# A change to a kernel

A Trainium2 kernel in raw Bass. Each change is traced through the code before it is run; then its result is given, and at the end why.

## The inputs

From the reference program:

~~~python
D_MODEL = 1024
BATCH = 1
SEQ = 256
DEPTH = 1
N_ATTN_HEADS = 8
ATTN_HEAD_DIM = 64
ATTN_WIDTH = N_ATTN_HEADS * ATTN_HEAD_DIM
MOBA_BLOCK = 256
MOBA_TOPK = 3
Q_BLOCK = 128
GMLP_GROUPS = 8
GMLP_GROUP_DIM = 64
GMLP_WIDTH = GMLP_GROUPS * GMLP_GROUP_DIM
GMLP_CHUNK = 128
IN_SPLITS = (ATTN_WIDTH, 2 * ATTN_WIDTH, 3 * ATTN_WIDTH,
             3 * ATTN_WIDTH + GMLP_WIDTH, 3 * ATTN_WIDTH + 2 * GMLP_WIDTH,
             3 * ATTN_WIDTH + 2 * GMLP_WIDTH + D_MODEL)
IN_COLS = 3 * ATTN_WIDTH + 2 * GMLP_WIDTH + 2 * D_MODEL
PEER_HEADS = 8
PEER_N_KEYS = 128
PEER_N_EXPERTS = PEER_N_KEYS * PEER_N_KEYS
PEER_QUERY_DIM = 256
PEER_HALF = PEER_QUERY_DIM // 2
PEER_TOPK = 16
PEER_TOKEN_BLOCK = 128
ALPHA = float((2.0 * DEPTH) ** 0.25)
BETA = float((8.0 * DEPTH) ** -0.25)
LN_EPS = 1e-5
kernel_name = 'moba_gmlp_peer_deepnorm_adaln_block'
_drawn_inputs = setup_inputs
def setup_inputs(seed: int = 0) -> dict:
    key = jax.random.key(seed)
    ks = jax.random.split(key, 24)
    L, D = DEPTH, D_MODEL
    nrm = lambda k, shape, s: jax.random.normal(k, shape, jnp.float32) * s
    return {
        'x': nrm(ks[0], (BATCH, SEQ, D), 1.0),
        'c': nrm(ks[1], (BATCH, D), 1.0),
        'w_cond': nrm(ks[2], (L, D, 6 * D), 0.2 * D ** -0.5),
        'b_cond': nrm(ks[3], (L, 6 * D), 0.01),
        'w_in': nrm(ks[4], (L, D, IN_COLS), D ** -0.5),
        'w_attn_up': nrm(ks[5], (L, ATTN_WIDTH, D), ATTN_WIDTH ** -0.5),
        'w_gmlp_up': nrm(ks[6], (L, GMLP_WIDTH, D), GMLP_WIDTH ** -0.5),
        'w_out': nrm(ks[7], (L, D, D), BETA * D ** -0.5),
        'sgu_ln_g': 1.0 + nrm(ks[8], (L, GMLP_GROUPS, GMLP_GROUP_DIM), 0.02),
        'sgu_ln_b': nrm(ks[9], (L, GMLP_GROUPS, GMLP_GROUP_DIM), 0.02),
        'w_spatial': nrm(ks[10], (L, GMLP_GROUPS, GMLP_CHUNK, GMLP_CHUNK), 0.5 * GMLP_CHUNK ** -0.5),
        'b_spatial': 1.0 + nrm(ks[11], (L, GMLP_GROUPS, GMLP_CHUNK), 0.02),
        'ln1_g': 1.0 + nrm(ks[12], (L, D), 0.02),
        'ln1_b': nrm(ks[13], (L, D), 0.02),
        'w_peer_q': nrm(ks[14], (L, D, PEER_HEADS * PEER_QUERY_DIM), D ** -0.5),
        'peer_sub_keys': nrm(ks[15], (L, PEER_HEADS, 2, PEER_N_KEYS, PEER_HALF), PEER_HALF ** -0.5),
        'peer_u': nrm(ks[16], (L, PEER_N_EXPERTS, D), D ** -0.5),
        'peer_v': nrm(ks[17], (L, PEER_N_EXPERTS, D), BETA),
        'ln2_g': 1.0 + nrm(ks[18], (L, D), 0.02),
        'ln2_b': nrm(ks[19], (L, D), 0.02),
    }
def setup_inputs(seed=0):
    import zlib
    import numpy as np
    out = dict(_drawn_inputs(seed))
    spreads = {}
    factors = {'sgu_ln_g': 15.884,
     'sgu_ln_b': 17.181,
     'b_spatial': 3.417,
     'ln2_g': 24.55,
     'ln2_b': 23.992}
    for name, (base, spread) in spreads.items():
        noise = np.random.default_rng([zlib.crc32(name.encode()), seed]).standard_normal(out[name].shape)
        drawn = base * np.exp(spread * noise) if base else spread * noise
        out[name] = __import__('jax').numpy.asarray(drawn.astype(out[name].dtype))
    for name, factor in factors.items():
        out[name] = (out[name] * factor).astype(out[name].dtype)
    return out
~~~

## The kernel

This version passes the check below. Parts that the changes do not touch are left out, as marked.

~~~python
from contextlib import ExitStack
import concourse.bass as bass
from concourse import mybir
F32 = mybir.dt.float32
I32 = mybir.dt.int32
U32 = mybir.dt.uint32
ALU = mybir.AluOpType
ACT = mybir.ActivationFunctionType
AX_X = mybir.AxisListType.X
P = 128
SEQ = 256
D = 1024
TILES = SEQ // P
KC = D // P
HEADS = 8
HD = 64
WIDTH = HEADS * HD
WC = WIDTH // P
BLK = 512
SLOTS = 4
PAIRS = TILES * HEADS
NKEYS = 128
TOPK = 16
GROUP = 8
SHIFT, MASK = 4, TOPK - 1
ALPHA = 2.0 ** 0.25
# ... lines 27 to 39 stand in the diff
def build(nc, x, c, w_cond, b_cond, w_in, w_attn_up, w_gmlp_up, w_out, sgu_ln_g, sgu_ln_b,
          w_spatial, b_spatial, ln1_g, ln1_b, w_peer_q, peer_sub_keys, peer_u, peer_v, ln2_g, ln2_b, out):
    with ExitStack() as ctx:
        def sb(name, shape, dt=F32):
            return ctx.enter_context(nc.sbuf_tensor(name, shape, dt))
        def sem(name):
            return ctx.enter_context(nc.semaphore(name))
        x_sb = sb("x_sb", [P, TILES, D])
        h_sb = sb("h_sb", [P, TILES, D])
        hT = sb("hT", [P, KC, SEQ])
        wpq = sb("wpq", [P, HEADS * KC * 256])
        small = sb("small", [P, 3 * 1024])
        cond = sb("cond", [P, 4, D])
        ln1 = sb("ln1", [P, 2, D])
        ln2 = sb("ln2", [P, 2, D])
        keysT = sb("keysT", [P, 2 * HEADS, NKEYS])
        ring = sb("ring", [P, ROWS * D])
        ident = sb("ident", [P, P])
        ones = sb("ones", [P, P])
        zero_tile = sb("zero_tile", [P, P])
        c_col = sb("c_col", [P, 3, KC])
        mod1 = sb("mod1", [P, 2, KC])
        stats = sb("stats", [P, 8, 2, 6])
        moments = sb("moments", [P, 8, 2])
        std = sb("std", [P, 8, 2])
# ... lines 65 to 70 left out
        kT = wpq[:, 1024:2048].rearrange("p (c t) -> p c t", c=WC)
        v_sb = wpq[:, 2048:3072].rearrange("p (t n) -> p t n", t=TILES)
        negdist = wpq[:, 3072:3456]
        probs = wpq[:, 3456:4224].rearrange("p (a n) -> p a n", a=2)
# ... lines 75 to 89 stand in the diff
        gv_g = gv_flat.rearrange("p (g n) -> p g n", n=HD)
        attnT = small[:, 2048:3072].rearrange("p (c t) -> p c t", c=WC)
        spat_nat = small[:, 2048:3072].rearrange("p (g s) -> p g s", s=P)
# ... lines 93 to 97 left out
        q_tok = small[:, 1024:1280]
# ... lines 99 to 114 left out
        wts = small[:, 2854:2870].rearrange("p (a k) -> p a k", a=2)
# ... lines 116 to 119 left out
        u_ring = [row(UROW, e) for e in range(GROUP)]
        v_ring = [row(VROW, e) for e in range(GROUP)]
        def slot(b):
            return ring[:, SLOT[b] * KC * BLK:(SLOT[b] + 1) * KC * BLK]
        bank = [ctx.enter_context(nc.psum_tensor(f"bank{i}", [P, BLK], F32)) for i in range(8)]
        PIECE_BANKS = (0, 1)
        SCORE_BANKS = (2, 3)
        TURN_BANK, GATE_BANK, ATTN_BANK, COND_BANK = 4, 5, 6, 7
        UP_BANKS = ((0, 1, 4, 5), (4, 5, 2, 3))
        OUT_BANKS = ((2, 3), (4, 5))
        XT_BANKS, HT_BANKS = (2, 3, 4, 5), (6, 7)
        WT_BANKS = (2, 3, 4, 5, 6, 2)
        Q_BANK, QT_BANK = 0, 1
        ACC_BANKS = ((2, 3), (4, 5))
        x_in = sem("x_in")
        c_in = sem("c_in")
        bcond_in = [sem(f"bcond_in{i}") for i in range(2)]
# ... lines 137 to 144 stand in the diff
        u_in = [sem(f"u_in{i}") for i in range(GROUP)]
        v_in = [sem(f"v_in{i}") for i in range(GROUP)]
        out_stored = sem("out_stored")
        consts = sem("consts")
        spat_masked = sem("spat_masked")
# ... lines 150 to 156 stand in the diff
        cacc_ready = sem("cacc_ready")
        cond_sum = sem("cond_sum")
        cond_saved = sem("cond_saved")
        xT_ready = sem("xT_ready")
        mod1_ready = sem("mod1_ready")
        wT_ready = sem("wT_ready")
        wT_saved = sem("wT_saved")
        hT_saved_act = sem("hT_saved_act")
        hT_saved_dve = sem("hT_saved_dve")
# ... lines 166 to 180 left out
        gate_ready = sem("gate_ready")
        gate_saved = sem("gate_saved")
# ... lines 183 to 188 stand in the diff
        qT_ready = sem("qT_ready")
        qT_saved = sem("qT_saved")
# ... lines 191 to 196 left out
        dots_done = sem("dots_done")
        gelu_done = sem("gelu_done")
        wts_ready = sem("wts_ready")
        diag_ready = sem("diag_ready")
        v_used = sem("v_used")
        out_ready = sem("out_ready")
# ... lines 203 to 209 left out
        def _(sp):
# ... lines 211 to 217 left out
            sp.dma_start(x_sb[:], x[0].rearrange("(t p) d -> p t d", p=P)).then_inc(x_in, 16)
            for n, b in enumerate(STREAM):
                kind, i = b
                if n >= SLOTS:
# ... lines 222 to 227 stand in the diff
                        sp.wait_ge(up_ready, KC)
# ... lines 229 to 256 stand in the diff
            nc.gpsimd.memset(eps[:], EPS).then_inc(consts, 1)
            nc.gpsimd.memset(ident[:], 0.0).then_inc(consts, 1)
            nc.gpsimd.memset(zero_tile[:], 0.0).then_inc(consts, 1)
            nc.gpsimd.iota(iota_i[:, 0:P], pattern=[[1, P]], base=0, channel_multiplier=-1).then_inc(consts, 1)
            nc.gpsimd.iota(iota_i[:, P:3 * P], pattern=[[1, 2 * P]], base=-P, channel_multiplier=-1).then_inc(consts, 1)
            nc.gpsimd.iota(iota_i[:, 3 * P:3 * P + TOPK], pattern=[[1, TOPK]], base=0, channel_multiplier=0).then_inc(consts, 1)
# ... lines 263 to 265 left out
            nc.gpsimd.tensor_copy(negdist, iota_i[:, 0:3 * P]).then_inc(consts, 1)
            nc.gpsimd.tensor_copy(iota16[:], iota_i[:, 3 * P:3 * P + TOPK]).then_inc(consts, 1)
# ... lines 268 to 275 left out
            def gather_pair(i, a):
# ... lines 277 to 282 left out
                for g in range(2):
# ... lines 284 to 288 left out
                    for e in range(GROUP):
                        if e % 2 == 0:
                            hold(pool, pool_turn, v_used, GROUP * n + e + 2)
                        gather(peer_v, v_ring, e, first + e, v_in)
            with pool.Fori(0, PAIRS // 2) as i:
                gather_pair(i, 0)
                gather_pair(i, 1)
# ... lines 296 to 302 stand in the diff
                act.wait_ge(var_ready, n + 1)
                nc.scalar.activation(std[:, n, 0:1], moments[:, n, 1:2], ACT.Sqrt, bias=eps[:]).then_inc(std_ready, 1)
# ... lines 305 to 326 stand in the diff
                    nc.scalar.activation(hT[:, 4 * r:4 * r + 4, t * P:(t + 1) * P],
                                         bank[HT_BANKS[r]][:].rearrange("p (k n) -> p k n", n=P), ACT.Copy).then_inc(h2T_saved, 1)
            def piece(n):
                b, half = n // 2, n % 2
                act.wait_ge(piece_ready, n + 1)
                src = bank[PIECE_BANKS[n % 2]][:]
                two = slice(2 * half, 2 * half + 2)
                if b == IN_Q:
                    ins = nc.scalar.activation(qT[:, two, :].rearrange("p c t -> p (c t)"), src, ACT.Copy, scale=HD ** -0.5)
# ... lines 336 to 339 left out
                elif b == IN_GU:
                    ins = nc.scalar.activation(uT[:, two, :].rearrange("p c t -> p (c t)"), src, ACT.Gelu)
                elif b == IN_GV:
                    ins = nc.scalar.activation(gv[:, half, :], src, ACT.Gelu)
                else:
                    which = int(b >= IN_GG)
                    first = 4 * (b - (IN_GG if which else IN_GA)) + 2 * half
                    ins = nc.scalar.activation(gates_v[:, :, first:first + 2, which, :],
                                               src.rearrange("p (c t n) -> p t c n", c=2, t=TILES), ACT.Tanh, scale=0.5)
# ... lines 349 to 358 stand in the diff
            nc.scalar.activation(gst[:, 2, :], gst[:, 1, :], ACT.Sqrt, bias=eps[:], scale=1.0 / HD).then_inc(gstd_ready, 1)
            for j in range(HEADS + 2):
                if j < HEADS:
                    for t in range(TILES):
                        act.wait_ge(max_ready, 2 * j + t + 1)
                        cols = slice(0, P) if t == 0 else slice(P, 3 * P)
# ... lines 365 to 367 left out
                if 1 <= j <= HEADS:
# ... lines 369 to 371 left out
                    nc.scalar.activation(probsT[:, (j - 1) % 2, :], bank[TURN_BANK][:, 0:3 * P], ACT.Copy).then_inc(turned_saved, 1)
                if j >= 3 and j % 2 == 1:
                    m = (j - 3) // 2
                    act.wait_ge(attn_ready, 2 * m + 2)
# ... lines 376 to 383 stand in the diff
                nc.scalar.activation(sc, bank[QT_BANK][:, 256:512], ACT.Copy).then_inc(s_saved, 1)
            def softmax_exp(p, a):
# ... lines 386 to 388 left out
            def weigh(i, a, following=True):
# ... lines 390 to 392 left out
                for g in range(2):
                    n = 2 * p + g
# ... lines 395 to 401 stand in the diff
                    if g == 0 and following:
                        softmax_exp(p + 1, 1 - a)
# ... lines 404 to 421 left out
        def _(dve):
            steps = [0]
            def link(ins):
                steps[0] += 1
                ins.then_inc(dve_step, 1)
                dve.wait_ge(dve_step, steps[0])
            V = nc.vector
            def variance(n, src):
                for i in range(2):
                    last = V.bn_stats(stats[:, n, i, :], src[:, i * BLK:(i + 1) * BLK])
                    if i == 0:
                        last.then_inc(dve_step, 1)
                        steps[0] += 1
                link(last)
                V.bn_aggr(moments[:, n, :], stats[:, n, :, :].rearrange("p a b -> p (a b)")).then_inc(var_ready, 1)
            def normalise(n, dst, src):
                dve.wait_ge(std_ready, n + 1)
                link(V.reciprocal(std[:, n, 1:2], std[:, n, 0:1]))
                return V.tensor_scalar(dst, src, moments[:, n, 0:1], std[:, n, 1:2], ALU.subtract, ALU.mult)
# ... lines 441 to 444 left out
            link(V.scalar_tensor_tensor(out=c_col[:, 2, :], in0=c_col[:, 1, :], scalar=1.0, in1=c_col[:, 0, :],
                                        op0=ALU.add, op1=ALU.mult))
            link(V.tensor_scalar(c_col[:, 2, :], c_col[:, 2, :], 0.5, None, ALU.mult))
            for t in range(TILES):
# ... lines 449 to 464 stand in the diff
                dve.wait_ge(cond_sum, n + 1)
                row = n // 2 - 2
                part = cond[:, row, (n % 2) * BLK:(n % 2 + 1) * BLK]
                one = 0.0 if row == SH2 else 1.0
                V.scalar_tensor_tensor(out=part, in0=bank[COND_BANK][:], scalar=one, in1=part,
                                       op0=ALU.add, op1=ALU.add).then_inc(cond_saved, 1)
            for n in range(4):
                cond_block(n)
            dve.wait_ge(cond_sum, 4)
            V.tensor_copy(mod1[:, 0, :], bank[COND_BANK][:, 0:KC]).then_inc(mod1_ready, 1)
            V.tensor_scalar(mod1[:, 1, :], bank[COND_BANK][:, KC:2 * KC], 1.0, None, ALU.add).then_inc(mod1_ready, 1)
# ... lines 476 to 496 left out
            V.tensor_reduce(gst[:, 1, :], sq, AX_X, ALU.add).then_inc(gvar_ready, 1)
# ... lines 498 to 500 left out
            dve.wait_ge(sgu_in, 32)
            for i, op in ((0, ALU.mult), (1, ALU.add)):
                ins = V.tensor_tensor(gv, gv, sgu_gb[:, i, :].unsqueeze(1).broadcast_to([P, TILES, WIDTH]), op)
                if i == 0:
                    link(ins)
# ... lines 506 to 513 stand in the diff
                if j >= 2:
                    dve.wait_ge(turned, j - 1)
# ... lines 516 to 518 left out
                for t in range(TILES):
                    cols = slice(0, P) if t == 0 else slice(P, 3 * P)
                    V.tensor_reduce(amax[:, j, t:t + 1], pj[:, cols], AX_X, ALU.max, negate=True).then_inc(max_ready, 1)
# ... lines 522 to 533 left out
            def merge(t):
                tmp = scratch[:, 0:BLK]
                for r in range(KC // 2):
                    n = (KC // 2) * t + r
                    dve.wait_ge(up_ready, n + 1)
                    if n:
                        dve.wait_ge(merged, n)
                    g0 = (t * KC + 2 * r) * 2 * P
                    link(V.scalar_tensor_tensor(out=tmp, in0=gates[:, g0:g0 + BLK], scalar=1.0, in1=bank[UP_BANKS[t][r]][:],
                                                op0=ALU.add, op1=ALU.mult))
                    halves = tmp.rearrange("p (k a n) -> p k a n", k=2, a=2)
                    V.tensor_tensor(hT[:, 2 * r:2 * r + 2, t * P:(t + 1) * P], halves[:, :, 0, :], halves[:, :, 1, :],
# ... lines 546 to 560 stand in the diff
                    self.p, self.n = p, n
                def __call__(self, *many):
                    for ins in many:
                        self.n += 1
                        ins.then_inc(topk_step, 1)
# ... lines 566 to 615 left out
            def dots(i, a, t, following=True):
                p = 2 * i + a
                for g in range(2):
                    for e in range(GROUP):
                        dve.wait_ge(u_in[e], 16 * (2 * p + g + 1))
                        V.tensor_tensor_reduce(u_ring[e], u_ring[e], h_sb[:, t, :], 1.0, 0.0, ALU.mult, ALU.add,
                                               acol[:, g, e:e + 1]).then_inc(dots_done, 1)
                    if g == 0 and following:
                        topk_halves(p + 1)
                    weights(p, a, g)
# ... lines 626 to 653 stand in the diff
            topk_sums(0, 0)
            dots(0, 0, 0)
            norm_and_modulate(1)
            dots(0, 1, 0)
# ... lines 658 to 664 stand in the diff
            dve.wait_ge(ln2_in, 32)
# ... lines 666 to 672 stand in the diff
            pe.wait_ge(consts, 8)
            for t in range(TILES):
                pe.wait_ge(xn_done, t + 1)
                for k in range(KC):
# ... lines 677 to 690 stand in the diff
                pe.wait_ge(cacc_ready, n + 1)
                if n > 4:
                    pe.wait_ge(cond_saved, n - 4)
                T.matmul(bank[COND_BANK][:], ones[:], cacc[:, n % 2, :], start=True, stop=True).then_inc(cond_sum, 1)
# ... lines 695 to 703 left out
            def piece(n):
# ... lines 705 to 710 left out
                dst = bank[PIECE_BANKS[n % 2]]
                if b in (IN_V, IN_GV):
                    for k in range(KC):
                        last = T.matmul(dst[:], hT[:, k, half * P:(half + 1) * P], w[:, k, :], start=(k == 0), stop=(k == KC - 1))
# ... lines 715 to 734 stand in the diff
                cond_total(4 + b)
            def scores(j):
                rows = slice(HD * (j % 2), HD * (j % 2) + HD)
# ... lines 738 to 741 left out
                dst = bank[SCORE_BANKS[j % 2]]
                T.matmul(dst[:, 0:P], qT[rows, j // 2, 0:P], kT[rows, j // 2, 0:P], start=True, stop=True)
                T.matmul(dst[:, P:3 * P], qT[rows, j // 2, P:SEQ], kT[rows, j // 2, :], start=True, stop=True).then_inc(scores_ready, 1)
# ... lines 745 to 751 left out
            def attend(j):
# ... lines 753 to 755 left out
                rows = slice(HD * (j % 2), HD * (j % 2) + HD)
                col = (j // 2 % 2) * SEQ
                dst = bank[ATTN_BANK]
                vh = [v_sb[:, t, j * HD:(j + 1) * HD] for t in range(TILES)]
                pt = probsT[:, j % 2, :]
                T.matmul(dst[rows, col:col + P], vh[0], pt[:, 0:P], start=True, stop=True)
                T.matmul(dst[rows, col + P:col + SEQ], vh[0], pt[:, P:2 * P], start=True, stop=False)
                T.matmul(dst[rows, col + P:col + SEQ], vh[1], pt[:, 2 * P:3 * P], start=False, stop=True).then_inc(attn_ready, 1)
# ... lines 764 to 770 stand in the diff
                    rows = slice(HD * (g % 2), HD * (g % 2) + HD)
# ... lines 772 to 779 stand in the diff
                    scores(j)
                    piece(2 * IN_GA + j)
                if 1 <= j <= HEADS:
# ... lines 783 to 790 left out
            def up(t):
                for r in range(KC // 2):
                    if t == 1 and r == 2:
                        pe.wait_ge(var_ready, 3)
                    for k2 in range(2):
                        n = 2 * r + k2
                        for m, (w, src) in enumerate(ups):
                            for k in range(WC):
                                last = T.matmul(bank[UP_BANKS[t][r]][:, (2 * k2 + m) * P:(2 * k2 + m + 1) * P],
                                                w[:, k, n * P:(n + 1) * P], src[:, k, t * P:(t + 1) * P],
# ... lines 801 to 828 stand in the diff
                    last = T.matmul(bank[QT_BANK][:, (2 + m) * P:(3 + m) * P], qTs[:, m, :],
                                    keysT[:].rearrange("p m n -> p (m n)")[:, bass.ds((2 * h + m) * NKEYS, NKEYS)],
                                    start=True, stop=True)
                last.then_inc(s_ready, 1)
            def clear(t):
                for m in range(2):
                    last = T.matmul(bank[ACC_BANKS[t][m]][:, 0:BLK], zeros, h_sb[:, t, m * BLK:(m + 1) * BLK], start=True,
                                    stop=False, skip_group_check=True)
                return last
            def add_rows(i, a, t, following=None):
                p = 2 * i + a
                if following is not None:
                    pe.wait_ge(s_saved, p + 1)
# ... lines 842 to 855 stand in the diff
            pe.wait_ge(gate_saved, 2)
            pe.wait_ge(attn_saved, WC)
# ... lines 858 to 863 left out
            pe.wait_ge(wpq_in[0], 16 * EARLY)
# ... lines 865 to 900 left out
~~~

## The check

Each version is built for the chip and then run in the instruction-level simulator with its race detector on. The run must end, and the outputs must be finite and agree with the reference within bounds. A version can fail by a data race, a semaphore race, a deadlock, NaN or inf, wrong values, a read of memory that it has not written, or a refusal by the build. The simulator fills memory that was never written with NaN and refuses most reads of bytes that still belong to an earlier tile.

## Change 1, to the kernel above

~~~diff
--- before.py
+++ after.py
@@ -27,13 +27,15 @@
 EPS = 1e-5
 LOWEST = -3.0e38
 FAR = -1.0e30
-STREAM = [("c", 0), ("c", 1), ("c", 2), ("c", 3), ("in", 0), ("c", 4), ("in", 1), ("c", 5), ("in", 2), ("c", 6),
+STREAM = [("c", 0), ("c", 1), ("c", 2), ("c", 3), ("in", 0), ("in", 1), ("c", 4), ("in", 2), ("c", 5), ("c", 6),
           ("in", 3), ("c", 7), ("in", 4), ("c", 8), ("in", 5), ("c", 9), ("in", 6), ("c", 10), ("in", 7), ("c", 11),
           ("in", 8), ("ua", 0), ("ug", 0), ("o", 0), ("o", 1)]
 SLOT = {b: n % SLOTS for n, b in enumerate(STREAM)}
 TURN = {b: n // SLOTS for n, b in enumerate(STREAM)}
 IN_Q, IN_K, IN_V, IN_GU, IN_GV, IN_GA, IN_GG = 0, 1, 2, 3, 4, 5, 7
 PIECES = 18
+DVE_ROWS = (1, 3, 5)
+PE_ROWS = tuple(e for e in range(GROUP) if e not in DVE_ROWS)
 GT1, SH2, SC2, GT2 = range(4)
 LN_G, LN_B = 0, 1
 UROW, VROW, ROWS = 4, 12, 16
@@ -75,15 +77,15 @@
         probsT = wpq[:, 4224:4992].rearrange("p (a n) -> p a n", a=2)
         spatT = wpq[:, 4992:6016].rearrange("p (g t) -> p g t", t=P)
         sgu_gb = wpq[:, 6016:7040].rearrange("p (a n) -> p a n", a=2)
-        brow = wpq[0:1, 7040:8064]
-        iota_i = wpq[:, 8064:8464].bitcast(I32)
-        EARLY = 4
-        cacc = wpq[:, 8464:9488].rearrange("p (a n) -> p a n", a=2)
-        scratch = wpq[:, 9488:10512]
+        b_spat = wpq[:, 7040:7552].rearrange("p (c t) -> p c t", c=WC)
+        iota_i = wpq[:, 7552:7952].bitcast(I32)
+        EARLY = 6
         gates = wpq[:, 12288:16384]
         gates_v = gates.rearrange("p (t k a n) -> p t k a n", t=TILES, k=KC, a=2)
-        b1_row = wpq[0:1, 0:2 * D]
-        keys_nat = wpq[:, 12288:14336].rearrange("p (m d) -> p m d", d=NKEYS)
+        b1 = wpq[0:2 * KC, 0:P]
+        keys_nat = wpq[:, 8192:10240].rearrange("p (m d) -> p m d", d=NKEYS)
+        cacc = ln2[:, 0, :].rearrange("p (a n) -> p a n", a=2)
+        scratch = ln2[:, 1, :]
         uT = small[:, 0:1024].rearrange("p (c t) -> p c t", c=WC)
         gv_flat = small[:, 1024:2048]
         gv = gv_flat.rearrange("p (t n) -> p t n", t=TILES)
@@ -137,8 +139,9 @@
         keys_in = sem("keys_in")
         spat_in = sem("spat_in")
         sgu_in = sem("sgu_in")
-        brow_in = sem("brow_in")
+        b_spat_in = sem("b_spat_in")
         w_arrived = [sem(f"w_arrived{i}") for i in range(SLOTS)]
+        c3_first = sem("c3_first")
         ln1_in = sem("ln1_in")
         ln2_in = sem("ln2_in")
         wpq_in = [sem(f"wpq_in{i}") for i in range(2)]
@@ -150,7 +153,6 @@
         dve_step = sem("dve_step")
         topk_step = sem("topk_step")
         silu_tanh = sem("silu_tanh")
-        silu_done = sem("silu_done")
         var_ready = sem("var_ready")
         std_ready = sem("std_ready")
         xn_done = sem("xn_done")
@@ -183,6 +185,7 @@
         up_ready = sem("up_ready")
         merged = sem("merged")
         o_ready = sem("o_ready")
+        acc_ready = sem("acc_ready")
         h2_ready = sem("h2_ready")
         q_ready = sem("q_ready")
         q_saved = sem("q_saved")
@@ -222,6 +225,8 @@
                     old, j = STREAM[n - SLOTS]
                     if old == "c":
                         sp.wait_ge(cacc_ready, j + 1)
+                        if j < 4:
+                            sp.wait_ge(cond_sum, j + 1)
                     elif old == "in":
                         sp.wait_ge(piece_ready, 2 * j + 2)
                     else:
@@ -229,28 +234,35 @@
                 if kind in up_of:
                     sp.dma_start(slot(b).rearrange("p (k n) -> p k n", k=WC), up_of[kind]).then_inc(w_arrived[SLOT[b]], 16)
                 else:
-                    sp.dma_start(slot(b).rearrange("p (k n) -> p k n", k=KC),
-                                 w_of[kind][:, :, i * BLK:(i + 1) * BLK]).then_inc(w_arrived[SLOT[b]], 16)
-                if b == ("in", 0):
+                    dst, src = slot(b).rearrange("p (k n) -> p k n", k=KC), w_of[kind][:, :, i * BLK:(i + 1) * BLK]
+                    if b == ("c", 3):
+                        sp.dma_start(dst[:, 0:KC // 2, :], src[:, 0:KC // 2, :]).then_inc(c3_first, 16)
+                        dst, src = dst[:, KC // 2:KC, :], src[:, KC // 2:KC, :]
+                    sp.dma_start(dst, src).then_inc(w_arrived[SLOT[b]], 16)
+                if b == ("c", 4):
                     sp.dma_start(cond[:].rearrange("p a n -> p (a n)"),
                                  b_cond[0:1, 2 * D:6 * D].broadcast_to([P, 4 * D])).then_inc(bcond_in[1], 16)
                 if b == ("c", 10):
-                    for params, g, b_, landed in ((ln1, ln1_g, ln1_b, ln1_in), (ln2, ln2_g, ln2_b, ln2_in)):
-                        sp.dma_start(params[:, LN_G, :], g[0:1, :].broadcast_to([P, D])).then_inc(landed, 16)
-                        sp.dma_start(params[:, LN_B, :], b_[0:1, :].broadcast_to([P, D])).then_inc(landed, 16)
+                    sp.dma_start(ln1[:, LN_G, :], ln1_g[0:1, :].broadcast_to([P, D])).then_inc(ln1_in, 16)
+                    sp.dma_start(ln1[:, LN_B, :], ln1_b[0:1, :].broadcast_to([P, D])).then_inc(ln1_in, 16)
             wq_of = w_peer_q[0].rearrange("(k p) n -> p k n", p=P)
             for h in range(HEADS):
                 if h == 0:
                     sp.wait_ge(attn_ready, HEADS)
-                    sp.wait_ge(gate_ready, 2)
-                if h == EARLY:
-                    sp.wait_ge(merged, 4 * TILES)
+                    sp.wait_ge(gate_saved, 2)
+                if h >= EARLY:
+                    sp.wait_ge(merged, 4 * (h - EARLY + 1))
                 sp.dma_start(wpq[:, h * KC * 256:(h + 1) * KC * 256].rearrange("p (k n) -> p k n", k=KC),
                              wq_of[:, :, h * 256:(h + 1) * 256]).then_inc(wpq_in[int(h >= EARLY)], 16)
+            sp.wait_ge(cond_sum, 12)
+            sp.dma_start(ln2[:, LN_G, :], ln2_g[0:1, :].broadcast_to([P, D])).then_inc(ln2_in, 16)
+            sp.dma_start(ln2[:, LN_B, :], ln2_b[0:1, :].broadcast_to([P, D])).then_inc(ln2_in, 16)
             for t in range(TILES):
-                sp.wait_ge(out_ready, t + 1)
-                sp.dma_start(out[0, t * P:(t + 1) * P, :], h_sb[:, t, :]).then_inc(out_stored, 16)
-            sp.wait_ge(out_stored, 16 * TILES)
+                for i in range(2):
+                    sp.wait_ge(out_ready, 2 * t + i + 1)
+                    cols = slice(i * BLK, (i + 1) * BLK)
+                    sp.dma_start(out[0, t * P:(t + 1) * P, cols], h_sb[:, t, cols]).then_inc(out_stored, 16)
+            sp.wait_ge(out_stored, 16 * 2 * TILES)
         @block.gpsimd
         def _(pool):
             nc.gpsimd.memset(ones[:], 1.0).then_inc(consts, 1)
@@ -296,7 +308,7 @@
         @block.scalar
         def _(act):
             act.dma_start(c_col[:, 0, :], c[0].rearrange("(p k) -> p k", k=KC)).then_inc(c_in, 16)
-            act.dma_start(b1_row, b_cond[0:1, 0:2 * D]).then_inc(bcond_in[0], 16)
+            act.dma_start(b1, b_cond[0, 0:2 * D].rearrange("(k n) -> k n", n=P)).then_inc(bcond_in[0], 16)
             act.wait_ge(c_in, 16)
             nc.scalar.activation(c_col[:, 1, :], c_col[:, 0, :], ACT.Tanh, scale=0.5).then_inc(silu_tanh, 1)
             def root(n):
@@ -305,22 +317,24 @@
             act.wait_ge(consts, 2)
             root(0)
             root(1)
-            act.wait_ge(mod1_ready, 2)
-            act.dma_start(spat_nat, w_spatial[0].rearrange("g t s -> t g s")).then_inc(spat_in, 16)
-            act.dma_start(brow, b_spatial[0:1].rearrange("a g t -> a (g t)")).then_inc(brow_in, 16)
-            act.dma_start(keys_nat, peer_sub_keys[0].rearrange("h c n d -> n (h c) d")).then_inc(keys_in, 16)
-            for i, v in enumerate((sgu_ln_g, sgu_ln_b)):
-                act.dma_start(sgu_gb[:, i, :], v[0:1].rearrange("a g d -> a (g d)").broadcast_to([P, WIDTH])).then_inc(sgu_in, 16)
             def save_wT(n):
                 act.wait_ge(wT_ready, n + 1)
                 dst = spatT[:, 4 * n:4 * n + 4, :] if n < 2 else keysT[:, 4 * n - 8:4 * n - 4, :]
                 nc.scalar.activation(dst.rearrange("p g t -> p (g t)"), bank[WT_BANKS[n]][:], ACT.Copy).then_inc(wT_saved, 1)
             act.wait_ge(xT_ready, 1)
+            act.wait_ge(mod1_ready, 2)
             for r in (0, 2):
                 for m in range(2):
                     k = 2 * r + m
                     nc.scalar.activation(hT[:, k, :], bank[XT_BANKS[r]][:, m * SEQ:(m + 1) * SEQ], ACT.Identity,
                                          scale=mod1[:, 1, k:k + 1], bias=mod1[:, 0, k:k + 1]).then_inc(hT_saved_act, 1)
+            act.dma_start(spat_nat, w_spatial[0].rearrange("g t s -> t g s")).then_inc(spat_in, 16)
+            act.dma_start(keys_nat, peer_sub_keys[0].rearrange("h c n d -> n (h c) d")).then_inc(keys_in, 16)
+            for i in range(2):
+                act.dma_start(b_spat[i * HD:(i + 1) * HD, :, :], b_spatial[0].rearrange("(c a) t -> a c t", a=2)[i:i + 1]
+                              .broadcast_to([HD, WC, P])).then_inc(b_spat_in, 16)
+            for i, v in enumerate((sgu_ln_g, sgu_ln_b)):
+                act.dma_start(sgu_gb[:, i, :], v[0:1].rearrange("a g d -> a (g d)").broadcast_to([P, WIDTH])).then_inc(sgu_in, 16)
             def save_h2T(t):
                 act.wait_ge(h2T_ready, t + 1)
                 for r in range(2):
@@ -349,10 +363,10 @@
                 ins.then_inc(piece_saved, 1)
             for n in range(2 * IN_GA):
                 piece(n)
-                if n == 1:
+                if n == 3:
                     save_wT(0)
                     save_wT(1)
-                if n == 3:
+                if n == 5:
                     for m in range(2, 6):
                         save_wT(m)
             act.wait_ge(gvar_ready, 1)
@@ -376,8 +390,9 @@
                     nc.scalar.activation(attnT[:, m, :], bank[ATTN_BANK][:, (m % 2) * SEQ:(m % 2 + 1) * SEQ],
                                          ACT.Copy).then_inc(attn_saved, 1)
             def save_scores(p):
-                act.wait_ge(q_ready, p + 1)
-                nc.scalar.activation(q_tok, bank[Q_BANK][:, 0:256], ACT.Copy).then_inc(q_saved, 1)
+                if not (isinstance(p, int) and p == 0):
+                    act.wait_ge(q_ready, p)
+                    nc.scalar.activation(q_tok, bank[Q_BANK][:, 0:256], ACT.Copy).then_inc(q_saved, 1)
                 act.wait_ge(qT_ready, p + 1)
                 nc.scalar.activation(qTs.rearrange("p c t -> p (c t)"), bank[QT_BANK][:, 0:256], ACT.Copy).then_inc(qT_saved, 1)
                 act.wait_ge(s_ready, p + 1)
@@ -395,7 +410,7 @@
                     act.wait_ge(dots_done, GROUP * n + 2 * GROUP)
                     nc.scalar.activation(gcol[:, g, :], acol[:, g, :], ACT.Gelu).then_inc(gelu_done, 1)
                     act.wait_ge(wts_ready, n + 1)
-                    for e in range(GROUP):
+                    for e in PE_ROWS if (following, g) == (False, 1) else range(GROUP):
                         if e % 2 == 0:
                             act.wait_ge(v_used, GROUP * n + e + 2)
                         nc.scalar.activation(diag[:, e, :], ident[:], ACT.Copy, scale=wts[:, g, e:e + 1]).then_inc(diag_ready, 1)
@@ -449,16 +464,22 @@
                 normalise(t, h_sb[:, t, :], x_sb[:, t, :]).then_inc(xn_done, 1)
             def cond_block(n):
                 b = ("c", n)
-                dve.wait_ge(w_arrived[SLOT[b]], 16 * (TURN[b] + 1))
+                if n == 3:
+                    dve.wait_ge(c3_first, 16)
+                else:
+                    dve.wait_ge(w_arrived[SLOT[b]], 16 * (TURN[b] + 1))
                 if n >= 2:
                     dve.wait_ge(cond_sum, n - 1)
                 w = slot(b).rearrange("p (k n) -> p k n", k=KC)
                 acc = cacc[:, n % 2, :]
                 link(V.tensor_scalar(acc, w[:, 0, :], c_col[:, 2, 0:1], None, ALU.mult))
-                for k in range(1, KC):
+                last_row = KC - 2 if n < 4 else KC - 1
+                for k in range(1, last_row + 1):
+                    if n == 3 and k == KC // 2:
+                        dve.wait_ge(w_arrived[SLOT[b]], 16)
                     ins = V.scalar_tensor_tensor(out=acc, in0=w[:, k, :], scalar=c_col[:, 2, k:k + 1], in1=acc,
                                                  op0=ALU.mult, op1=ALU.add)
-                    if k < KC - 1:
+                    if k < last_row:
                         link(ins)
                 ins.then_inc(cacc_ready, 1)
             def cond_save(n):
@@ -506,8 +527,16 @@
             ins.then_inc(vv_ready, 1)
             def save_gate(r):
                 dve.wait_ge(gate_ready, r + 1)
+                if r == 0:
+                    dve.wait_ge(b_spat_in, 32)
+                else:
+                    dve.wait_ge(gate_saved, r)
                 part = uT[:, 2 * r:2 * r + 2, :].rearrange("p c t -> p (c t)")
-                V.tensor_tensor(part, part, bank[GATE_BANK][:], ALU.mult).then_inc(gate_saved, 1)
+                gate = scratch[:, 0:BLK]
+                link(V.tensor_tensor(gate.rearrange("p (c t n) -> p c t n", c=2, t=TILES),
+                                     bank[GATE_BANK][:].rearrange("p (c t n) -> p c t n", c=2, t=TILES),
+                                     b_spat[:, 2 * r:2 * r + 2, :].unsqueeze(2).broadcast_to([P, 2, TILES, P]), ALU.add))
+                V.tensor_tensor(part, part, gate, ALU.mult).then_inc(gate_saved, 1)
             dve.wait_ge(consts, 12)
             for j in range(HEADS):
                 pj = probs[:, j % 2, :]
@@ -546,15 +575,29 @@
                                     ALU.add).then_inc(merged, 1)
             dve.wait_ge(piece_saved, PIECES)
             merge(0)
-            def residual(t, banks, gate, halve, dst):
+            def residual(n, t, banks, gate, halve, dst, ready, before, base=None):
                 for i in range(2):
                     cols = slice(i * BLK, (i + 1) * BLK)
-                    ins = V.scalar_tensor_tensor(out=dst[:, cols], in0=bank[banks[i]][:], scalar=halve,
-                                                 in1=cond[:, gate, cols], op0=ALU.mult, op1=ALU.mult)
-                    ins.then_inc(dve_step, 1)
-                    steps[0] += 1
-                dve.wait_ge(dve_step, steps[0])
-                link(V.scalar_tensor_tensor(out=dst, in0=x_sb[:, t, :], scalar=ALPHA, in1=dst, op0=ALU.mult, op1=ALU.add))
+                    dve.wait_ge(ready, before + i + 1)
+                    link(V.scalar_tensor_tensor(out=dst[:, cols], in0=bank[banks[i]][:], scalar=halve,
+                                                in1=cond[:, gate, cols], op0=ALU.mult, op1=ALU.mult))
+                    if base is None:
+                        link(V.scalar_tensor_tensor(out=dst[:, cols], in0=x_sb[:, t, cols], scalar=ALPHA,
+                                                    in1=dst[:, cols], op0=ALU.mult, op1=ALU.add))
+                    else:
+                        link(V.tensor_tensor(dst[:, cols], dst[:, cols], base[:, cols], ALU.add))
+                    link(V.bn_stats(stats[:, n, i, :], dst[:, cols]))
+                V.bn_aggr(moments[:, n, :], stats[:, n, :, :].rearrange("p a b -> p (a b)")).then_inc(var_ready, 1)
+            def scale_shift(n, dst, src, g, b):
+                dve.wait_ge(var_ready, n + 1)
+                link(V.scalar_tensor_tensor(out=src, in0=src, scalar=moments[:, n, 0:1], in1=g,
+                                            op0=ALU.subtract, op1=ALU.mult))
+                dve.wait_ge(std_ready, n + 1)
+                link(V.reciprocal(std[:, n, 1:2], std[:, n, 0:1]))
+                for i in range(2):
+                    cols = slice(i * BLK, (i + 1) * BLK)
+                    yield V.scalar_tensor_tensor(out=dst[:, cols], in0=src[:, cols], scalar=std[:, n, 1:2], in1=b[:, cols],
+                                                 op0=ALU.mult, op1=ALU.add)
             TOPK_STEPS = 23
             class Steps:
                 def __init__(self, p, n):
@@ -626,28 +669,49 @@
                     if g == 0 and following:
                         topk_sums(p + 1, 1 - a)
             def norm_and_modulate(t):
+                n = 2 + 2 * t
                 ht, xt = h_sb[:, t, :], x_sb[:, t, :]
-                dve.wait_ge(o_ready, t + 1)
-                residual(t, OUT_BANKS[t], GT1, 0.5, ht)
-                variance(2 + 2 * t, ht)
-                link(normalise(2 + 2 * t, xt, ht))
-                link(V.tensor_tensor(xt, xt, ln1[:, LN_G, :], ALU.mult))
-                link(V.tensor_tensor(xt, xt, ln1[:, LN_B, :], ALU.add))
-                variance(3 + 2 * t, xt)
-                link(normalise(3 + 2 * t, ht, xt))
-                link(V.tensor_tensor(ht, ht, cond[:, SC2, :], ALU.mult))
-                V.tensor_tensor(ht, ht, cond[:, SH2, :], ALU.add).then_inc(h2_ready, 1)
-            def finish(t):
-                ht = h_sb[:, t, :]
-                dve.wait_ge(v_used, GROUP + HEADS * TOPK * (t + 1))
-                residual(t, ACC_BANKS[t], GT2, 1.0, ht)
-                variance(6 + t, ht)
-                link(normalise(6 + t, ht, ht))
-                link(V.tensor_tensor(ht, ht, ln2[:, LN_G, :], ALU.mult))
-                V.tensor_tensor(ht, ht, ln2[:, LN_B, :], ALU.add).then_inc(out_ready, 1)
+                residual(n, t, OUT_BANKS[t], GT1, 0.5, ht, o_ready, 2 * t)
+                for i, half in enumerate(scale_shift(n, xt, ht, ln1[:, LN_G, :], ln1[:, LN_B, :])):
+                    link(half)
+                    link(V.bn_stats(stats[:, n + 1, i, :], xt[:, i * BLK:(i + 1) * BLK]))
+                V.bn_aggr(moments[:, n + 1, :], stats[:, n + 1, :, :].rearrange("p a b -> p (a b)")).then_inc(var_ready, 1)
+                dve.wait_ge(var_ready, n + 2)
+                link(V.scalar_tensor_tensor(out=ht, in0=xt, scalar=moments[:, n + 1, 0:1], in1=cond[:, SC2, :],
+                                            op0=ALU.subtract, op1=ALU.mult))
+                dve.wait_ge(std_ready, n + 2)
+                link(V.reciprocal(std[:, n + 1, 1:2], std[:, n + 1, 0:1]))
+                for i in range(2):
+                    cols = slice(i * BLK, (i + 1) * BLK)
+                    V.scalar_tensor_tensor(out=ht[:, cols], in0=ht[:, cols], scalar=std[:, n + 1, 1:2],
+                                           in1=cond[:, SH2, cols], op0=ALU.mult, op1=ALU.add).then_inc(h2_ready, 1)
+            def own_rows():
+                n, t = 2 * PAIRS - 1, TILES - 1
+                base = u_ring[0]
+                dve.wait_ge(wts_ready, n + 1)
+                dve.wait_ge(dots_done, GROUP * (n + 2))
+                for e in DVE_ROWS:
+                    dve.wait_ge(v_in[e], 16 * (n + 1))
+                    if e == DVE_ROWS[0]:
+                        link(V.tensor_scalar(base, v_ring[e], wts[:, 1, e:e + 1], None, ALU.mult))
+                    else:
+                        link(V.scalar_tensor_tensor(out=base, in0=v_ring[e], scalar=wts[:, 1, e:e + 1], in1=base,
+                                                    op0=ALU.mult, op1=ALU.add))
+                link(V.tensor_tensor(base, base, cond[:, GT2, :], ALU.mult))
+                link(V.scalar_tensor_tensor(out=base, in0=x_sb[:, t, :], scalar=ALPHA, in1=base, op0=ALU.mult, op1=ALU.add))
+                return base
+            def finish(t, base=None):
+                n, ht = 6 + t, h_sb[:, t, :]
+                if t == 0:
+                    residual(n, t, ACC_BANKS[t], GT2, 1.0, ht, v_used, GROUP + HEADS * TOPK - 1)
+                else:
+                    residual(n, t, ACC_BANKS[t], GT2, 1.0, ht, acc_ready, 0, base)
+                for half in scale_shift(n, ht, ht, ln2[:, LN_G, :], ln2[:, LN_B, :]):
+                    half.then_inc(out_ready, 1)
             dve.wait_ge(ln1_in, 32)
             dve.wait_ge(cond_saved, 8)
             norm_and_modulate(0)
+            dve.wait_ge(h2_ready, 2)
             merge(1)
             dve.sem_inc(dots_done, GROUP)
             topk_halves(0)
@@ -658,7 +722,7 @@
             with dve.Fori(1, HEADS // 2) as i:
                 dots(i, 0, 0)
                 dots(i, 1, 0)
-            dve.wait_ge(h2_ready, TILES)
+            dve.wait_ge(h2_ready, 2 * TILES)
             with dve.Fori(HEADS // 2, PAIRS // 2 - 1) as i:
                 dots(i, 0, 1)
                 dots(i, 1, 1)
@@ -666,7 +730,7 @@
             finish(0)
             dots(PAIRS // 2 - 1, 0, 1)
             dots(PAIRS // 2 - 1, 1, 1, following=False)
-            finish(1)
+            finish(1, own_rows())
         @block.tensor
         def _(pe):
             T = nc.tensor
@@ -677,14 +741,22 @@
                     last = T.transpose(bank[XT_BANKS[k // 2]][:, k % 2 * SEQ + t * P:k % 2 * SEQ + (t + 1) * P],
                                        h_sb[:, t, k * P:(k + 1) * P], ident[:])
             last.then_inc(xT_ready, 1)
+            pe.wait_ge(bcond_in[0], 16)
+            T.matmul(bank[COND_BANK][:, 0:2 * KC], b1, ident[0:2 * KC, 0:2 * KC], start=True, stop=False, skip_group_check=True)
             def cond_columns(n):
+                b = ("c", n)
+                w = slot(b).rearrange("p (k n) -> p k n", k=KC)
+                pe.wait_ge(w_arrived[SLOT[b]], 16)
+                for m in range(BLK // P):
+                    k = n * (BLK // P) + m
+                    T.matmul(bank[COND_BANK][:, k:k + 1], w[:, KC - 1, m * P:(m + 1) * P], c_col[:, 2, KC - 1:KC],
+                             start=False, stop=False, skip_group_check=True)
                 pe.wait_ge(cacc_ready, n + 1)
                 for m in range(BLK // P):
                     k = n * (BLK // P) + m
-                    T.matmul(bank[COND_BANK][:, k:k + 1], cacc[:, n % 2, m * P:(m + 1) * P], ones[:, 0:1], start=True, stop=False)
-                    last = T.matmul(bank[COND_BANK][:, k:k + 1], b1_row[:, k * P:(k + 1) * P], ones[0:1, 0:1], start=False, stop=True)
+                    last = T.matmul(bank[COND_BANK][:, k:k + 1], cacc[:, n % 2, m * P:(m + 1) * P], ones[:, 0:1],
+                                    start=False, stop=True, skip_group_check=True)
                 last.then_inc(cond_sum, 1)
-            pe.wait_ge(bcond_in[0], 16)
             for n in range(4):
                 cond_columns(n)
             def cond_total(n):
@@ -715,20 +787,21 @@
                 else:
                     for m in range(2):
                         col = (2 * half + m) * P
-                        for k in range(KC):
+                        for i, k in enumerate(HT_ORDER):
+                            if (n, m) == (0, 0):
+                                pe.wait_ge(hT_saved_dve if k // 2 % 2 else hT_saved_act, i // 2 + 1)
                             last = T.matmul(dst[:, m * SEQ:(m + 1) * SEQ], w[:, k, col:col + P], hT[:, k, :],
-                                            start=(k == 0), stop=(k == KC - 1))
+                                            start=(i == 0), stop=(i == KC - 1))
                 last.then_inc(piece_ready, 1)
-            pe.wait_ge(hT_saved_act, 4)
-            pe.wait_ge(hT_saved_dve, 4)
+            HT_ORDER = (0, 2, 1, 3, 4, 6, 5, 7)
             for b in range(IN_GA):
                 piece(2 * b)
                 piece(2 * b + 1)
-                if b == 0:
+                if b == 1:
                     pe.wait_ge(spat_masked, 1)
                     turn_weights(0)
                     turn_weights(1)
-                if b == 1:
+                if b == 2:
                     pe.wait_ge(keys_in, 16)
                     for n in range(2, 6):
                         turn_weights(n)
@@ -764,7 +837,6 @@
             def spatial(r):
                 if r == 0:
                     pe.wait_ge(vv_ready, 1)
-                    pe.wait_ge(brow_in, 16)
                 else:
                     pe.wait_ge(gate_saved, r)
                 for g in range(4 * r, 4 * r + 4):
@@ -772,8 +844,7 @@
                     for t in range(TILES):
                         col = (g // 2 % 2) * SEQ + t * P
                         dst = bank[GATE_BANK][rows, col:col + P]
-                        T.matmul(dst, gv[:, t, g * HD:(g + 1) * HD], spatT[:, g, :], start=True, stop=False)
-                        last = T.matmul(dst, ones[0:1, 0:HD], brow[:, g * P:(g + 1) * P], start=False, stop=True)
+                        last = T.matmul(dst, gv[:, t, g * HD:(g + 1) * HD], spatT[:, g, :], start=True, stop=True)
                 last.then_inc(gate_ready, 1)
             for j in range(HEADS + 2):
                 if j < HEADS:
@@ -801,28 +872,36 @@
                                                 start=(k == 0), stop=(k == WC - 1))
                     last.then_inc(up_ready, 1)
             def project(t):
-                pe.wait_ge(merged, KC // 2 * (t + 1))
                 for m in range(2):
                     arrived(("o", m))
                     w = slot(("o", m)).rearrange("p (k n) -> p k n", k=KC)
                     for k in range(KC):
+                        if m == 0 and k % 2 == 0:
+                            pe.wait_ge(merged, KC // 2 * t + k // 2 + 1)
                         last = T.matmul(bank[OUT_BANKS[t][m]][:], hT[:, k, t * P:(t + 1) * P], w[:, k, :],
                                         start=(k == 0), stop=(k == KC - 1))
-                last.then_inc(o_ready, 1)
+                    last.then_inc(o_ready, 1)
             def transpose_h(t):
-                pe.wait_ge(h2_ready, t + 1)
                 for k in range(KC):
+                    if k % (KC // 2) == 0:
+                        pe.wait_ge(h2_ready, 2 * t + k // (KC // 2) + 1)
                     last = T.transpose(bank[HT_BANKS[k // 4]][:, k % 4 * P:(k % 4 + 1) * P], h_sb[:, t, k * P:(k + 1) * P], ident[:])
                 last.then_inc(h2T_ready, 1)
             def retrieve(p, t):
                 h = p - HEADS * t
-                for k in range(KC):
-                    last = T.matmul(bank[Q_BANK][:, 0:256], hT[:, k, t * P:(t + 1) * P],
-                                    wpq[:, bass.ds((h * KC + k) * 256, 256)], start=(k == 0), stop=(k == KC - 1))
-                last.then_inc(q_ready, 1)
-                pe.wait_ge(q_saved, p + 1)
-                for m in range(2):
-                    last = T.transpose(bank[QT_BANK][:, m * P:(m + 1) * P], q_tok[:, m * P:(m + 1) * P], ident[:])
+                if isinstance(p, int) and p == 0:
+                    for m in range(2):
+                        for k in range(KC):
+                            last = T.matmul(bank[QT_BANK][:, m * P:(m + 1) * P], wpq[:, k * 256 + m * P:k * 256 + (m + 1) * P],
+                                            hT[:, k, t * P:(t + 1) * P], start=(k == 0), stop=(k == KC - 1))
+                else:
+                    for k in range(KC):
+                        last = T.matmul(bank[Q_BANK][:, 0:256], hT[:, k, t * P:(t + 1) * P],
+                                        wpq[:, bass.ds((h * KC + k) * 256, 256)], start=(k == 0), stop=(k == KC - 1))
+                    last.then_inc(q_ready, 1)
+                    pe.wait_ge(q_saved, p)
+                    for m in range(2):
+                        last = T.transpose(bank[QT_BANK][:, m * P:(m + 1) * P], q_tok[:, m * P:(m + 1) * P], ident[:])
                 last.then_inc(qT_ready, 1)
                 pe.wait_ge(qT_saved, p + 1)
                 for m in range(2):
@@ -842,14 +921,18 @@
                     retrieve(p + 1, following)
                 for g in range(2):
                     n = 2 * p + g
-                    for e in range(GROUP):
+                    rows = PE_ROWS if (following, g) == (None, 1) else range(GROUP)
+                    for i, e in enumerate(rows):
                         pe.wait_ge(v_in[e], 16 * (n + 1))
-                        pe.wait_ge(diag_ready, GROUP * n + e + 1)
-                        end = isinstance(p, int) and p % HEADS == HEADS - 1 and (g, e) == (1, GROUP - 1)
+                        pe.wait_ge(diag_ready, GROUP * n + i + 1)
+                        end = isinstance(p, int) and p % HEADS == HEADS - 1 and (g, i) == (1, len(rows) - 1)
                         for m in range(2):
                             last = T.matmul(bank[ACC_BANKS[t][m]][:], diag[:, e, :], v_ring[e][:, m * BLK:(m + 1) * BLK],
                                             start=False, stop=end, skip_group_check=True)
-                        last.then_inc(v_used, 1)
+                            if end and following is None:
+                                last.then_inc(acc_ready, 1)
+                        if not (end and following is None):
+                            last.then_inc(v_used, 1)
             zeros = zero_tile[:]
             arrived(("ua", 0))
             arrived(("ug", 0))
~~~

### Trace

1. The diff in order.
- STREAM reorders in1, c4, in2, c5. DVE_ROWS and PE_ROWS are added.
- wpq views move: b_spat 7040:7552, iota_i 7552:7952, keys_nat 8192:10240, b1 on 16 partitions. EARLY becomes 6. cacc and scratch move to ln2.
- Semaphores: b_spat_in, c3_first and acc_ready added; brow_in and silu_done removed.
- SP: cond_sum waits, c3 split, later ln2 loads, merged per head, half-row output.
- ACT: DMAs moved, save_wT later, save_scores(0) shortened, fewer final diagonals.
- DVE: cond_block leaves row 7 out for n<4; save_gate adds the bias; residual, scale_shift, norm_and_modulate, own_rows and finish are new or rewritten.
- PE: bias seed, row-7 matmuls, HT_ORDER, turn_weights later, per-half o_ready and h2_ready, direct qT for p=0, PE_ROWS.

2. STREAM positions: in0 4 (slot 0), in1 5 (slot 1), c4 6 (slot 2), in2 7 (slot 3), c5 8 (slot 0), c6 9 (slot 1), in3 10 (slot 2), c7 11 (slot 3). Can SP and PE block each other? c5 needs piece_ready 2, and PE wants c5 only after pieces 2 and 3. c6 needs piece_ready 4, before cond_total(6). c7 needs piece_ready 6, before cond_total(7). From position 10 the order is as before. No cycle.

3. c3: the first half raises c3_first to 16, the second w_arrived[3] to 16. DVE waits on the first for k 0..3 and on w_arrived at `k == KC // 2`. PE reads row 7 after w_arrived. Could in2 overwrite slot 3 before PE has read row 7? SP waits cacc_ready 4 and `sp.wait_ge(cond_sum, j + 1)` = 4, raised after the row-7 matmuls. Closed.

4. Row-7 matmuls read c_col[:, 2, 7] before any cacc_ready wait. Is that column written? DVE links both c_col writes before normalise raises xn_done, and PE waited xn_done 1 and 2 before the transposes. Closed. The seed `b1` [16,128] against ident[0:16,0:16] puts b1[k,:] in column k of bank 7, start=True. The next matmuls have start=False, so they add where the bits are set, as the Trainium skill's PSUM page states. cond_block sums rows 0..6 and PE adds row 7: complete. Bank 7 is next cleared by cond_total(4), after piece 0 has waited for hT saves that depend on mod1_ready.

5. b1 shares bytes with qT (assumed at wpq start). ACT writes there after piece_ready 1, and matmuls complete in program order, so b1 has been read.

6. HT_ORDER waits: k=0 act 1, 2 dve 1, 1 act 2, 3 dve 2, 4 act 3, 6 dve 3, 5 act 4, 7 dve 4. ACT saves 0,1,4,5. The DVE order stands in left-out lines; 2,3,6,7 fits the removed counts. Later pieces inherit all eight.

7. turn_weights(0,1) now follow piece 3 on PE, and ACT saves them after piece(3); 2..5 follow piece 5 on both. The orders agree.

8. Overlays. Heads 0..5 cover wpq 0:12288 and load after attn_ready 8 and `gate_saved` 2. b_spat's last reader precedes gate_saved 2; keys_nat was read by turn_weights long before. Gates t=0 are 12288:14336, exactly head 6, loaded at merged 4; t=1 is head 7, at merged 8. cacc's last read ends at cond_sum 12, and scratch's at merged 8, both waited before the ln2 loads. No writer is early.

9. save_gate: b_spat half i holds groups 2c+i, matching rows HD*(g%2) and chunk g//2. The broadcast has three free dims, strides 128, 0, 1. Both DMAs are awaited at 32. Scratch reuse in r=1 waits gate_saved 1. merge(0) writes scratch after up_ready 1, which follows PE's gate_saved 2.

10. project(1) may write bank 4 once merged is 5. Does DVE still read it? merge n=4 read bank 4 (r=0) and raised merged to 5. Bank 5 is written only at m=1, after merged 8. project(0) writes banks 2 and 3, not its merge's 0,1,4,5. up(1) at r=2 waits var_ready 3, raised after residual read banks 2 and 3. No collision.

11. o_ready now totals 4 and h2_ready 4. Visible waits: 2t+i+1, transpose halves 2t+1 and 2t+2, DVE 2 and 4. A left-out waiter on o_ready 2, for the v gathers, cannot be excluded. The printed holds use v_used, and its initial GROUP stands in left-out PE lines.

12. Norms: (src - mean)*g, then *rstd + b equals the old chain. n=2: var_ready 3, std_ready 3; second norm 4 and 4. t=1 uses 5 and 6; finish uses 7 and 8. Each in-place step before the last halves is linked, and the h2_ready and out_ready halves are disjoint.

13. p=0: wpq.T @ hT gives [query dim, token], as the transpose gave. The two groups in QT_BANK follow one another and nothing accumulates later. Its previous reader, merge(0) n=1, ended before project(0) finished. For p=1, q_ready and q_saved wait 1, the first increments. Counts agree; s_saved still guards the bank.

14. finish(0): waits v_used 136, then 137. Does 137 come? It is row 0 of p=8; DVE ran the dots for p=8..13 before finish(0), and for that row ACT and PE need nothing from finish(0). It comes.

15. Last group n=31: ACT diagonals 0,2,4,6,7 raise diag_ready to 253; PE waits 8*31+i+1 up to 253. ACT's v_used wait tops at 256 = 8+248, reached after n=30. Pool's last hold is 256 too. acc_ready goes 1 then 2, bank by bank, while PE writes only the other bank. own_rows waits wts_ready 32, dots_done 264 = 8+256, v_in 512. base = u_ring[0] has no later gather. Sum: ALPHA*x + GT2*(PE rows + DVE rows), complete.

16. Output: four stores, wait 64. Semaphores grow by one net. EARLY = 6 makes the PE wait 96, met by heads 0..5 before SP blocks on merged; the wpq_in[1] count is in left-out lines.

17. Forecast: no printed line yields a fault. The riskiest new access is PE's direct row-7 read, closed for slot reuse by `sp.wait_ge(cond_sum, j + 1)` and for c_col by xn_done. The residual doubt is a left-out wait on o_ready, h2_ready or wpq_in[1]. A pass is expected.

Verdict before the run: it passes the check (chance of passing: 83 in 100).

### Result

The version passed the check.

## Why change 1 passed

A near version failed with a data race:

~~~text
RaceCondition: Single-core race (core 0)
WRITE(wpq) without proper synchronization with prior op READ(wpq) which is DVE instruction #178, but this WRITE is only synchronized with DVE instructions through #176. The current op is SDMA packets on HWDGE queue of SP (qSPDynamicHW) engines 0,1,2,3,4,5,6,7,8,9,10,11,12,13,14,15 (#33 on engine 0).
Prior Instruction I-1262 : DVE TensorTensor wait:S[gate_ready]>=2 out=[dt.float32@ln2_set+1024:[[2048, 128], [1, 512]]] in=[dt.float32@bank5_set:[[512, 128], [1, 512]], dt.float32@wpq_set+7296:[[16384, 128], [128, 2], [0, 2], [1, 128]]] op=AluOpType.add  update:S[dve_step]++1
[cut]
~~~

From that version to this one (the hunks that bear on the fault; 5 others are left out):

~~~diff
--- before.py
+++ after.py
@@ -250,5 +250,5 @@
                 if h == 0:
                     sp.wait_ge(attn_ready, HEADS)
-                    sp.wait_ge(gate_ready, 2)
+                    sp.wait_ge(gate_saved, 2)
                 if h >= EARLY:
                     sp.wait_ge(merged, 4 * (h - EARLY + 1))
@@ -535,6 +537,5 @@
                                      bank[GATE_BANK][:].rearrange("p (c t n) -> p c t n", c=2, t=TILES),
                                      b_spat[:, 2 * r:2 * r + 2, :].unsqueeze(2).broadcast_to([P, 2, TILES, P]), ALU.add))
-                link(V.tensor_tensor(part, part, gate, ALU.mult))
-                V.sem_inc(gate_saved, 1)
+                V.tensor_tensor(part, part, gate, ALU.mult).then_inc(gate_saved, 1)
             dve.wait_ge(consts, 12)
             for j in range(HEADS):
~~~

The easiest place to break is the reuse of `wpq`. The new bias view `b_spat` is `wpq[:, 7040:7552]`, and `save_gate(1)` reads it from column 7296. The `w_peer_q` load for head 3 covers 6144:8192, so those bytes are overwritten.

In the old kernel PE added the bias, so `gate_ready` 2 also meant that it had been read. Now DVE reads it in a tensor_tensor add that starts only after `gate_ready` 2.

The near version kept `sp.wait_ge(gate_ready, 2)`. Its message names that add, I-1262, with input `wpq_set+7296` and `wait:S[gate_ready]>=2`. The DMA was ordered only through DVE #176, while the read was #178. That the write is head 3's load is likely: the message names the SP queue, not the head.

This version waits `sp.wait_ge(gate_saved, 2)`. The add is linked through `dve_step`, and the multiply after it carries `.then_inc(gate_saved, 1)`. So the second increment follows the second bias read.

The rule comes from the message and the code: an overwrite must be ordered after the last reader's completion, and a signal that only starts that reader does not order it.

The trace in hindsight. The forecast was right. Step 8 decided it: heads 0..5 load after `gate_saved` 2, and b_spat's last reader precedes that increment. Step 17 chose PE's row-7 read as the riskiest access, whereas the near run points to the `b_spat` reuse that step 8 closed. The pass settles, for the simulated run, the doubts of steps 11 and 16 about left-out waits on `o_ready`, `h2_ready` and the `wpq_in[1]` count. Step 5 rested on an assumed place for qT, step 6 on the unprinted DVE save order, and step 11 on the unprinted initial `v_used` increment. Behaviour on a chip: not run.

To carry over. When a change moves the reading of a buffer from one engine to another, check that every later overwrite of those bytes waits on a semaphore raised after the new reader completes, not on the one that lets it start.
